# A change to a kernel

A Trainium2 kernel in raw Bass. Each change is traced through the code before it is run; then its result is given, and at the end why.

## The inputs

From the reference program:

~~~python
D_MODEL = 1024
BATCH = 1
SEQ = 256
DEPTH = 2
GRID_W = 64
D_MIX = D_MODEL
GROUP_W = D_MIX // 4
HEAD_DIM = 64
CONV_A_WIDTH = 31
GQA_HEADS = GROUP_W // HEAD_DIM
GQA_KV_HEADS = 2
CHUNK = 128
SGU_GROUPS = GROUP_W // HEAD_DIM
SGU_GROUP_DIM = GROUP_W // SGU_GROUPS
MLA_HEADS = GROUP_W // HEAD_DIM
MLA_Q_LORA = 3 * D_MODEL // 16
MLA_KV_LORA = D_MODEL // 8
MLA_NOPE = 64
MLA_ROPE = 32
MLA_V = GROUP_W // MLA_HEADS
Q_BLOCK = 128
ROPE_THETA = 10000.0
D_FF = 2816
FFN_CONV_WIDTH = 3
DEEPNORM_ALPHA = (2 * DEPTH) ** 0.25
DEEPNORM_BETA = (8 * DEPTH) ** -0.25
LN_EPS = 1e-5
RMS_EPS = 1e-6
SPLIT_SIZES = (2 * GROUP_W,
               GQA_HEADS * HEAD_DIM,
               GQA_KV_HEADS * HEAD_DIM,
               GQA_KV_HEADS * HEAD_DIM,
               2 * GROUP_W,
               MLA_Q_LORA,
               MLA_KV_LORA,
               MLA_ROPE)
D_IN_PROJ = sum(SPLIT_SIZES)
FFN_RESIDUAL = 0.5
SSD_HEADS = 16
SSD_HEAD_DIM = 64
SSD_GROUPS = 2
BLOCK = 128
def setup_inputs(seed=0):
    out = dict(first_inputs(seed))
    for name, value in second_inputs(seed + 1).items():
        if name != "x":
            out[name + "_2"] = value
    return out
def setup_inputs(seed=0):
    import zlib
    import numpy as np
    out = dict(_drawn_inputs(seed))
    spreads = {}
    factors = {'conv_a_b': 6.826,
     'ln_a_g': 8.0,
     'ln_a_b': 8.0,
     'qk_norm_q': 8.0,
     'qk_norm_k': 8.0,
     'sgu_ln_g': 8.0,
     'sgu_ln_b': 8.0,
     'sgu_b': 8.0,
     'mla_q_norm': 8.0,
     'mla_kv_norm': 8.0,
     'ffn_conv_b': 5.047,
     'mem_norm_2': 7.318,
     'mem_knorm_2': 8.0,
     'ssd_conv_b_2': 3.876,
     'attn_bqkv_2': 4.558,
     'attn_qnorm_2': 7.924,
     'attn_knorm_2': 8.0,
     'attn_sinks_2': 117.503,
     'attn_bo_2': 4.145,
     'xattn_norm_2': 8.0,
     'xattn_qnorm_2': 8.0}
    for name, (base, spread) in spreads.items():
        noise = np.random.default_rng([zlib.crc32(name.encode()), seed]).standard_normal(out[name].shape)
        drawn = base * np.exp(spread * noise) if base else spread * noise
        out[name] = __import__('jax').numpy.asarray(drawn.astype(out[name].dtype))
    for name, factor in factors.items():
        out[name] = (out[name] * factor).astype(out[name].dtype)
    return out
~~~

## The kernel

This version passes the check below. Parts that the changes do not touch are left out, as marked.

~~~python
from contextlib import ExitStack
import numpy as np
import concourse.bass as bass
from concourse import mybir
ALU = mybir.AluOpType
ACT = mybir.ActivationFunctionType
F32 = mybir.dt.float32
F32R = mybir.dt.float32r
AX_X = mybir.AxisListType.X
P = 128
T = 256
TT = T // P
D = 1024
KT = D // P
# ... lines 15 to 34 left out
PICK_ROWS = 80
# ... lines 36 to 170 left out
    def next(self, sem, k=1):
        key = id(sem)
        self.value[key] = self.value.get(key, 0) + k
        if self.turn is None:
            return self.value[key]
        assert key in self.per, "a semaphore that the loop doesn't declare"
        return self.turn * self.per[key] + self.value[key]
# ... lines 178 to 189 left out
    def claim(self, bank, name):
        self.fills[bank] += 1
        assert name not in self.of, name
        self.of[name] = (bank, self.fills[bank])
        return self.fills[bank]
# ... lines 195 to 228 left out
def mixed_block_kernel(nc, inp, consts, mem_dram, out, upto=None):
# ... lines 230 to 234 left out
    with ExitStack() as ctx:
        def sb(name, shape, dt=F32):
            return ctx.enter_context(nc.sbuf_tensor(name, shape, dt))
        def sem(name):
            return ctx.enter_context(nc.semaphore(name))
        bank = [ctx.enter_context(nc.psum_tensor(f"bank{b}", [P, HALF], F32)) for b in range(8)]
# ... lines 241 to 248 left out
        s_parts = sb("s_parts", [P, T], F32R)
        pick_parts = [a.rearrange("p a b t -> p (a b t)") for a in (act_hi, act_lo)]
        mix = sb("mix", [P, 2 * KT, T])
# ... lines 252 to 257 left out
        eps = sb("eps", [P, 4])
# ... lines 259 to 276 left out
        work = sb("work", [P, WORK])
        top = {}
        def carve(phase, *dims, at=None):
            n = int(np.prod(dims))
            a = top.get(phase, 0) if at is None else at
            assert a + n <= WORK, (phase, a + n)
            if at is None:
                top[phase] = a + n
            v = work[:, a:a + n]
            if len(dims) == 2:
                return v.rearrange("p (a b) -> p a b", a=dims[0])
            if len(dims) == 3:
                return v.rearrange("p (a b c) -> p a b c", a=dims[0], b=dims[1])
            return v
# ... lines 291 to 302 left out
        a_acc = carve("mixer", 2, T)
        g_raw = carve("mixer", 3, T)
        a_sq = g_raw[:, 0:2, :]
        a_sd = g_raw[:, 2, :]
# ... lines 307 to 327 left out
        m_qr = carve("mixer", T, at=3584)
        pair_prob = (prob, g_prob)
        g_dev = carve("mixer", 4, TT)
# ... lines 331 to 336 stand in the diff
        p_rsum = carve("mixer", 2, 2, TT)
        s_seg = carve("ssd", 2, HALF, at=0)
        s_m = carve("ssd", 8, TT * P, at=2048)
        s_z = carve("ssd", TT, D)
        s_x = carve("ssd", 12, T)
        s_xtok = carve("ssd", TT, D)
        s_xr = s_x[:, 0:8, :].rearrange("p (t a) b -> p t (a b)", t=TT)
# ... lines 344 to 346 left out
        s_xs = prob[:, :, :].rearrange("p a b -> p (a b)")
        p_u = carve("ssd", 2, POOL_PAD + T, at=1024)
        p_a = mix[:, 0:3, :].rearrange("p a b -> p (a b)")[:, 0:2 * (POOL_PAD + T)].rearrange("p (a b) -> p a b", a=2)
# ... lines 350 to 352 left out
        s_acst = carve("ssd", T, at=1568)
# ... lines 354 to 385 left out
        ident = con[:, cols["ident"][0]:cols["ident"][0] + P]
        def cst(name):
            a, w = cols[name]
            return con[:, a:a + w]
# ... lines 390 to 401 left out
        bank_full = [sem(f"bank_full{b}") for b in range(8)]
# ... lines 403 to 417 left out
        var_ready = sem("var_ready")
        center_ready = sem("center_ready")
        silu_ready = sem("silu_ready")
# ... lines 421 to 426 stand in the diff
        sq_ready = sem("sq_ready")
        sq_added = sem("sq_added")
        query_squared = sem("query_squared")
# ... lines 430 to 438 left out
        cpre_ready = sem("cpre_ready")
        xbc_ready = sem("xbc_ready")
        dt_step = sem("dt_step")
# ... lines 442 to 447 stand in the diff
        m_ready = sem("m_ready")
        xs_ready = sem("xs_ready")
        skip_ready = sem("skip_ready")
# ... lines 451 to 453 left out
        vec_step = sem("vec_step")
# ... lines 455 to 471 left out
        RESIDUAL |= {("mix", l): (f"m{l}.out", None) for l in range(2)}
        RESIDUAL |= {("ffn", l): (f"conv{l}", None) for l in range(2)}
        VALUES_SAVED = {key: 16 * (4 + n) for n, key in enumerate(VALUE_JOBS)}
# ... lines 475 to 477 left out
        ORDER = [(tt, h) for tt in range(TT) for h in range(2)]
# ... lines 479 to 546 left out
        def _(pe):
            seen = Count()
            mm = pe.matmul
            def claim(b, name):
                n = names.claim(b, name)
                if n >= 2:
                    pe.wait_ge(bank_drained[b], n - 1)
                return bank[b]
            def taken(name):
                b, n = names.of[name]
                pe.wait_ge(bank_drained[b], n)
# ... lines 558 to 905 left out
            def mixer(l):
# ... lines 907 to 921 left out
                mm(bank[5][:, 0:T], cst("mean64"), g_sq[:, 2, :], start=True, stop=True).then_inc(bank_full[5], 1)
# ... lines 923 to 937 left out
                mm(bank[4][:, :], cst("rot_q"), g_raw[:, 0:2, :], start=True, stop=True).then_inc(bank_full[4], 1)
# ... lines 939 to 943 left out
                for v in range(2):
                    ins = mm(bank[7][:, T * v:T * v + T], cst(f"rotdup{v}"), g_raw[:, 2, :], start=True, stop=True)
# ... lines 946 to 948 left out
                mm(bank[3][:, 0:T], cst("ones"), m_sq[:, 2, :], start=True, stop=True)
                for tt in range(TT):
                    dst = bank[3][:, T + tt:T + tt + 1]
                    mm(dst, m_sq[:, 0, P * tt:P * tt + P], cst("ones")[:, 0:1], start=True, stop=False)
                    ins = mm(dst, m_sq[0:64, 1, P * tt:P * tt + P], cst("ones")[0:64, 0:1], start=False, stop=True)
# ... lines 954 to 979 left out
                def turn_probs(p):
                    pe.wait_ge(prob_ready, seen.next(prob_ready))
                    for i in range(2):
                        claim(2 + i, f"{t}.p{p}{i}")
                        for s in range(TT):
                            for tt in range(TT):
                                dst = T * s + P * tt
                                src = T * tt + P * s
                                ins = pe.transpose(bank[2 + i][:, dst:dst + P], pair_prob[p % 2][:, i, src:src + P],
                                                   ident)
# ... lines 990 to 1012 left out
                def mean_a():
                    pe.wait_ge(conv_ready, seen.next(conv_ready))
                    claim(0, f"{t}.amean")
                    for j in range(2):
                        ins = mm(bank[0][:, 0:T], cst("mean256"), a_acc[:, j, :], start=j == 0, stop=j == 1)
                    ins.then_inc(bank_full[0], 1)
# ... lines 1019 to 1027 stand in the diff
                w = raw_weights(f"mla{l}")
                first = First()
                uq, uq2 = w[:, 0:384], w[0:64, 384:768]
                ukv, sw = w[:, 768:1280], w[:, 1280:1792]
                claim(4, f"{t}.sw")
                for g in range(4):
                    ins = first(pe.transpose(bank[4][:, P * g:P * g + P], sw[:, P * g:P * g + P], ident))
# ... lines 1035 to 1041 left out
                mm(bank[5][:, T:2 * T], cst("mla_dup")[64:96, :], m_kr[64:96, :], start=True, stop=True)
                up_project(bank[5][:, 0:T], lambda w: w[:, 256:384]).then_inc(bank_full[5], 1)
                claim(6, f"{t}.mrr")
                mm(bank[6][:, T:2 * T], cst("mla_rotdup")[64:96, :], m_kr[64:96, :], start=True, stop=True)
# ... lines 1046 to 1052 left out
                mm(bank[6][:, 0:T], cst("mla_rot"), m_qr, start=True, stop=True).then_inc(bank_full[6], 1)
# ... lines 1054 to 1074 left out
                for tt, h in ORDER:
# ... lines 1076 to 1085 left out
                rows_of(0, 1)
                outputs(2)
                mean_a()
# ... lines 1089 to 1099 stand in the diff
                finish_rows(f"{t}.out", out_unit(units, 3))
            def ssd():
                turned("mix_norm_20")
# ... lines 1103 to 1109 left out
                def turn_inputs(tt):
                    for h in range(2):
                        b = 2 + h
                        claim(b, f"sxt{tt}{h}")
                        for k in range(4):
                            ins = pe.transpose(bank[b][:, P * k:P * k + P],
                                               s_x[:, 4 * h + k, P * tt:P * tt + P], ident)
                        ins.then_inc(bank_full[b], 1)
                def cumulate():
                    pe.wait_ge(adt_ready, seen.next(adt_ready))
                    adt = s_dt[:, 6, :]
                    claim(0, "sacs")
                    mm(bank[0][:, 0:32], cst("upto"), adt, start=True, stop=True)
                    mm(bank[0][:, 32:64], cst("ones"), adt, start=True, stop=True)
                    for tt in range(TT):
                        ins = mm(bank[0][0:PICK_ROWS, 64 + P * tt:64 + P * tt + P], s_adt[:, tt, 0:PICK_ROWS],
                                 cst("upto"), start=True, stop=True)
                    ins.then_inc(bank_full[0], 1)
                def turn_keys():
                    claim(5, "sbt")
                    for g in range(2):
                        ins = pe.transpose(bank[5][:, P * g:P * g + P], s_x[:, 8 + g, 0:P], ident)
                    ins.then_inc(bank_full[5], 1)
                def products():
                    claim(6, "scb")
                    for g in range(2):
                        for tt in range(TT):
                            ins = mm(bank[6][:, T * g + P * tt:T * g + P * tt + P], s_x[:, 8 + g, P * tt:P * tt + P],
# ... lines 1138 to 1144 stand in the diff
                        claim(2 + g, f"sst{g}")
                        mm(bank[2 + g][:, :], s_btok[:, g, :], s_xs[:, HALF * g:HALF * g + HALF], start=True,
                           stop=True).then_inc(bank_full[2 + g], 1)
# ... lines 1148 to 1153 left out
                def rows(hp):
                    b = (0, 5)[hp % 2]
                    claim(b, f"srow{hp}")
                    for e in range(2):
                        h = 2 * hp + e
                        ins = mm(bank[b][:, T * e:T * e + T],
                                 pick_parts[h // 8][0:PICK_ROWS, P * (h % 8):P * (h % 8) + P],
                                 s_parts[0:PICK_ROWS, :], start=True, stop=True)
# ... lines 1162 to 1164 left out
                def outputs(g):
                    pe.wait_ge(m_ready, seen.next(m_ready, 4))
                    for tt in range(TT):
                        b = ((4, 3), (2, 3))[g][tt]
                        claim(b, f"syd{g}{tt}")
                        for h in range(8):
                            hh = 8 * g + h
                            ins = mm(bank[b][:, 64 * h:64 * h + 64], s_m[:, h, P * tt:P * tt + P],
                                     s_xr[:, tt, 64 * hh:64 * hh + 64], start=True, stop=True)
                        ins.then_inc(bank_full[b], 1)
                def pool_outputs():
                    w = raw_weights("pool").rearrange("p (a b) -> p a b", a=8)
                    first = First()
                    for k in range(4):
# ... lines 1179 to 1181 left out
                        src = mix[:, 8 + 2 * k:10 + 2 * k, :]
# ... lines 1183 to 1192 left out
                for tt in range(TT):
                    ins = pe.transpose(bank[0][:, 16 * tt:16 * tt + 16], s_acst[0:16, P * tt:P * tt + P],
                                       ident[0:16, 0:16])
# ... lines 1196 to 1218 left out
                pe.wait_ge(xr_ready, seen.next(xr_ready))
# ... lines 1220 to 1238 left out
            def swa():
# ... lines 1240 to 1243 left out
                def key_mean_squares():
                    pe.wait_ge(sq_ready, seen.next(sq_ready))
                    claim(3, "wms")
                    mm(bank[3][:, :], cst("mean64"), w_sq[:, 0:2, :], start=True, stop=True).then_inc(bank_full[3], 1)
# ... lines 1248 to 1374 left out
        def _(act):
            seen = Count()
            def step(ins):
                ins.then_inc(act_step, 1)
                act.wait_ge(act_step, seen.next(act_step))
            def full(name):
                b, n = names.of[name]
                act.wait_ge(bank_full[b], n)
                return bank[b]
            def taken(name):
                b, n = names.of[name]
                act.wait_ge(bank_drained[b], n)
            def drained(name, ins):
                ins.then_inc(bank_drained[names.of[name][0]], 1)
# ... lines 1389 to 1391 left out
            def split():
                q = split_next[0]
                split_next[0] += 1
                slot, value, begun, n = split_waits(q)
                act.wait_ge(landed[slot], value)
                if begun is not None:
                    act.wait_ge(unit_passed, begun)
                copy(w_hi[:, q % RING, 0:n], raw[:, slot, 0:n]).then_inc(hi_ready, 1)
# ... lines 1400 to 1405 left out
            def take_stream(tag, gain, bias=None):
                for k in range(KT):
# ... lines 1408 to 1411 left out
                    if bias is None:
                        act.activation(xt_hi[:, k, :], src, ACT.Identity, scale=gain(k),
                                       bias=0.0).then_inc(xhi_ready, 1)
# ... lines 1415 to 1425 left out
            def start():
# ... lines 1427 to 1430 left out
                for tt in range(TT):
                    step(act.activation(z[:, tt, :], memx[:, tt, :], ACT.Square, accum_out=st[:, tt:tt + 1]))
                    act.activation(st[:, 2 + tt:3 + tt], st[:, tt:tt + 1], ACT.Sqrt, scale=1.0 / D,
                                   bias=eps[:, 1:2]).then_inc(sd_ready, 1)
# ... lines 1435 to 1454 left out
                for tt in range(TT):
                    act.wait_ge(var_ready, seen.next(var_ready))
                    act.activation(sd[:, tt:tt + 1], mv[:, tt, 1:2], ACT.Sqrt, bias=eps[:, 0:1]).then_inc(sd_ready, 1)
# ... lines 1458 to 1474 left out
            def deviation(tag, h):
                b = full(f"{tag}.ms{h}")
                drained(f"{tag}.ms{h}", act.activation(x_sd[:, h, :], b[:, 0:T], ACT.Sqrt, bias=eps[:, 1:2]))
# ... lines 1478 to 1482 left out
            def norm(tag, l):
                if tag in ("mix", "ffn"):
                    for tt in range(TT):
                        act.wait_ge(var_ready, seen.next(var_ready))
                        act.activation(sd[:, tt:tt + 1], mv[:, tt, 1:2], ACT.Sqrt,
                                       bias=eps[:, 0:1]).then_inc(sd_ready, 1)
# ... lines 1489 to 1502 left out
                def deviations(t0, t1):
                    act.activation(sd[:, t0:t1], st[:, t0:t1], ACT.Sqrt, scale=1.0 / D,
                                   bias=eps[:, 1:2]).then_inc(sd_ready, 1)
# ... lines 1506 to 1581 left out
            def attention(heads, tag, behind={}):
                def result(h):
                    d = heads[h]
                    if d["last"]:
                        g = sum(e["last"] for e in heads[:h])
                        b = full(f"{tag}.o{g}")
                        if len(d["v"]) == 2:
                            drained(f"{tag}.o{g}", copy(mix[:, d["tile"]:d["tile"] + 2, :], b[:, :]))
                        else:
                            drained(f"{tag}.o{g}", copy(mix[:, d["tile"], :], b[:, 0:T]))
                for h, d in enumerate(heads):
                    act.wait_ge(max_ready, seen.next(max_ready))
                    b = full(f"{tag}.s{h}")
                    for t in range(TT):
                        at, n = d["at"][t], d["keys"][t]
                        scale = qscale[:, h, t:t + 1] if d["scale"] is None else d["scale"]
                        ins = act.activation(prob[:, h % 2, at:at + n], b[:, at:at + n], ACT.Exp,
                                             scale=scale, bias=nmax[:, h % 2, t:t + 1],
# ... lines 1600 to 1615 left out
            def mixer(l):
# ... lines 1617 to 1636 left out
                drained(f"{t}.kms", act.activation(g_sd[:, 2, :], k[:, 0:T], ACT.Sqrt, bias=eps[:, 1:2]))
                k = full(f"{t}.qss")
                drained(f"{t}.qss", act.activation(g_dev.rearrange("p a b -> p (a b)"), k[:, 0:8], ACT.Sqrt, scale=64.0,
                                                   bias=eps[:, 2:3]))
# ... lines 1641 to 1648 left out
                act.activation(m_sd[:, 1, :], b[:, 0:T], ACT.Sqrt, scale=1.0 / 128, bias=eps[:, 1:2])
                drained(f"{t}.cms", act.activation(m_dev[:, :], b[:, T:T + TT], ACT.Sqrt, scale=0.5, bias=eps[:, 3:4]))
                def exponentials(p, parts=(0, 1)):
                    if 0 in parts:
                        act.wait_ge(max_ready, seen.next(max_ready))
                    for i in parts:
                        b = full(f"{t}.s{p}{i}")
                        for tt in range(TT):
                            scale = g_qs[:, 2 * p + i, tt:tt + 1] if p < 2 else m_qs[:, tt:tt + 1]
                            ins = act.activation(pair_prob[p % 2][:, i, T * tt:T * tt + T], b[:, T * tt:T * tt + T],
                                                 ACT.Exp, scale=scale, bias=p_nmax[:, p % 2, i, tt:tt + 1],
# ... lines 1660 to 1670 left out
                    copy(act_hi[:, 0, p % 2, :], b[:, 0:T]).then_inc(rounded, 1)
                def squares_a():
                    taken(f"{t}.amean")
# ... lines 1674 to 1680 stand in the diff
                        ins = act.activation(mix[:, j, :], a_acc[:, j, :], ACT.Silu,
                                             scale=par_col("ln_a_g", 2 * l + j), bias=par_col("ln_a_b", 2 * l + j))
                    ins.then_inc(branch_a, 1)
# ... lines 1684 to 1703 left out
                act.activation(sd[:, 0:TT], mv[:, :, 1], ACT.Sqrt, bias=eps[:, 0:1]).then_inc(sd_ready, 1)
# ... lines 1705 to 1707 left out
                result(1)
                exponentials(2, (1,))
                exponentials(3)
# ... lines 1711 to 1721 stand in the diff
            def ssd():
                def pool_input(k):
                    b = full(f"sp{k}")
# ... lines 1725 to 1730 left out
                def turned_inputs(tt):
                    for h in range(2):
                        b = full(f"sxt{tt}{h}")
                        drained(f"sxt{tt}{h}", copy(s_xtok[:, tt, HALF * h:HALF * h + HALF], b[:, :]))
# ... lines 1735 to 1740 left out
                def squares(g):
                    for tt in range(TT):
                        act.wait_ge(y_ready, seen.next(y_ready))
                        i = 2 * tt + g
                        step(act.activation(s_xr[:, tt, HALF * g:HALF * g + HALF],
                                            s_xtok[:, tt, HALF * g:HALF * g + HALF],
                                            ACT.Square, accum_out=st[:, 8 + i:9 + i]))
                        act.activation(st[:, 16 + i:17 + i], st[:, 8 + i:9 + i], ACT.Sqrt,
                                       scale=1.0 / HALF, bias=eps[:, 1:2]).then_inc(sd_ready, 1)
                split()
                for j in range(6):
                    split()
                    b = full(f"sx{j}")
                    for e in range(2):
                        k = 2 * j + e
                        ins = act.activation(s_x[:, k, :], b[:, T * e:T * e + T], ACT.Identity,
                                             scale=par_col("ssd_conv_w_2", 36 + k), bias=par_col("ssd_conv_b_2", k))
# ... lines 1758 to 1761 left out
                drained("sdtt", copy(s_acst[0:16, :], b[0:16, 0:T]))
# ... lines 1763 to 1767 left out
                act.activation(s_dt[:, 2, :], s_dt[:, 1, :], ACT.Exp).then_inc(dt_exp, 1)
                act.wait_ge(dt_step, seen.next(dt_step))
                act.activation(s_dt[:, 4, :], s_dt[:, 3, :], ACT.Ln).then_inc(dt_exp, 1)
                pool_input(0)
                turned_inputs(0)
                split()
                pool_input(1)
# ... lines 1775 to 1781 stand in the diff
                pool_input(2)
                for g in range(2):
                    b = full(f"sst{g}")
# ... lines 1785 to 1806 left out
                for k in range(4):
                    b = full(f"spo{k}")
                    for j in range(2):
                        ins = act.activation(mix[:, 8 + 2 * k + j, :], b[:, T * j:T * j + T], ACT.Copy,
# ... lines 1811 to 1816 left out
                for b in (0, 2):
                    full(f"sy.t{b}")
                    for j in range(2):
                        k = 4 * (b // 2) + 2 * j
                        ins = act.activation(mix[:, k, :], bank[b][:, T * j:T * j + T], ACT.Identity,
# ... lines 1822 to 1827 left out
            def swa():
                def keys():
                    b = full("w4")
                    for i in range(2):
                        ins = act.activation(w_q[:, 8 + i, :], b[:, T * i:T * i + T], ACT.Identity,
                                             bias=par_col("attn_bqkv_2", 8 + i))
# ... lines 1834 to 1836 left out
                def key_deviation():
                    b = full("wms")
                    drained("wms", act.activation(w_sq[:, 0:2, :], b[:, :], ACT.Sqrt, bias=eps[:, 1:2]))
                def queries(j):
                    b = full(f"w{j}")
                    for i in range(2):
                        k = 2 * j + i
                        ins = act.activation(w_sq[:, 2 + 2 * (j % 2) + i, :], b[:, T * i:T * i + T], ACT.Square,
                                             bias=par_col("attn_bqkv_2", k))
                    ins.then_inc(sq_ready, 1)
                    for i in range(2):
                        k = 2 * j + i
                        ins = act.activation(w_q[:, k, :], b[:, T * i:T * i + T], ACT.Identity,
                                             scale=par_col("attn_qnorm_2"), bias=w_gained[:, k:k + 1])
                    drained(f"w{j}", ins)
                def deviations(j):
                    b = full(f"wss{j}")
                    part = w_sd[:, 2 * j:2 * j + (2 if j < 2 else 4), :, :].rearrange("p a b c -> p (a b c)")
                    drained(f"wss{j}", act.activation(part, b[:, 0:8 if j < 2 else 16], ACT.Sqrt, scale=64.0,
                                                      bias=eps[:, 2:3]))
                def exponentials(p):
                    act.wait_ge(max_ready, seen.next(max_ready))
                    for e in range(2):
                        for tt, n, at in ((0, P, 0), (1, T, P)):
                            part = w_prob[:, 2 * (p % 3) + e, at:at + n]
                            act.activation(part, part, ACT.Exp, scale=w_qs[:, p, e, tt:tt + 1],
                                           bias=w_nmax[:, p % 2, e, tt:tt + 1],
                                           accum_out=w_expsum[:, p % 2, e, tt:tt + 1])
                    for e in range(2):
                        ins = act.activation(w_sinkexp[:, p % 2, e, :], w_nmax[:, p % 2, e, :], ACT.Exp,
                                             bias=w_sink[:, 0, 2 * p + e:2 * p + e + 1])
# ... lines 1868 to 1920 left out
            def xattn(l):
# ... lines 1922 to 1932 left out
                act.activation(qscale[:, :, :], qscale[:, :, :], ACT.Sqrt).then_inc(sd_ready, 1)
# ... lines 1934 to 1939 left out
        def _(dve):
            seen = Count()
            def step(ins):
                ins.then_inc(vec_step, 1)
                dve.wait_ge(vec_step, seen.next(vec_step))
            def full(name):
                b, n = names.of[name]
                dve.wait_ge(bank_full[b], n)
                return bank[b]
            def taken(name):
                b, n = names.of[name]
                dve.wait_ge(bank_drained[b], n)
            def drained(name, ins):
                ins.then_inc(bank_drained[names.of[name][0]], 1)
            def stt(out, in0, scalar, in1, op0, op1):
                return dve.scalar_tensor_tensor(out=out, in0=in0, scalar=scalar, in1=in1, op0=op0, op1=op1)
            def tt_(out, in0, in1, op):
                return dve.tensor_tensor(out=out, in0=in0, in1=in1, op=op)
            def spread(ap, n):
                return ap.unsqueeze(1).broadcast_to([ap.shape[0], n, ap.shape[1]])
            def over(ap, n):
                return ap.unsqueeze(2).broadcast_to([ap.shape[0], ap.shape[1], n])
# ... lines 1962 to 1965 left out
            def split():
                q = split_next[0]
                split_next[0] += 1
                slot, _, _, n = split_waits(q)
                dve.wait_ge(hi_ready, q + 1)
                tt_(w_lo[:, q % RING, 0:n], raw[:, slot, 0:n], w_hi[:, q % RING, 0:n].bitcast(F32),
                    ALU.subtract).then_inc(unit_split, 1)
            def split_half(i):
                q = split_next[0]
                slot, n = split_waits(q)[0], UNIT // 2
                dve.wait_ge(hi_ready, q + 1)
                part = slice(n * i, n * i + n)
                ins = tt_(w_lo[:, q % RING, part], raw[:, slot, part], w_hi[:, q % RING, part].bitcast(F32), ALU.subtract)
                if i:
                    ins.then_inc(unit_split, 1)
                    split_next[0] += 1
            def split_in_loop(tag, k, turn):
# ... lines 1983 to 1985 left out
                tt_(w_lo[:, q % RING, :], raw[:, slot, :], w_hi[:, q % RING, :].bitcast(F32),
                    ALU.subtract).then_inc(unit_split, 1)
            def split_operand(side, src):
                step(dve.tensor_copy(act_hi[:, side, :, :], src))
                tt_(act_lo[:, side, :, :], src, act_hi[:, side, :, :].bitcast(F32),
                    ALU.subtract).then_inc(act_split, 1)
# ... lines 1992 to 2004 left out
            def take_stream(tag, gain, biased=False):
                if biased:
                    for pair in range(4):
# ... lines 2008 to 2014 left out
                        tt_(xt_lo[:, part, :], xt_raw[:, part, :], xt_hi[:, part, :].bitcast(F32),
                            ALU.subtract).then_inc(xlo_ready, 1)
# ... lines 2017 to 2051 left out
            def start():
# ... lines 2053 to 2059 left out
                for tt in range(TT):
                    dve.wait_ge(sd_ready, seen.next(sd_ready))
                    step(dve.reciprocal(rs[:, tt:tt + 1], st[:, 2 + tt:3 + tt]))
# ... lines 2063 to 2106 left out
            def norm(tag, l):
                if tag in ("mix", "ffn"):
# ... lines 2109 to 2113 left out
            def layer_norm(tag, l):
# ... lines 2115 to 2118 left out
                def normed(tt, c0, n):
                    dve.tensor_scalar(z[:, tt, c0:c0 + n], x[:, tt, c0:c0 + n], mv[:, tt, 0:1], rs[:, tt:tt + 1],
                                      ALU.subtract, ALU.mult).then_inc(z_ready, 1)
# ... lines 2122 to 2131 left out
                stats_of(1, 1)
                aggregate(1)
                normed(0, 0, D)
# ... lines 2135 to 2140 stand in the diff
                    dve.wait_ge(wide_in, 32 * 5)
                    dve.wait_ge(z_ready, seen.next(z_ready, 3))
                    for tt in range(TT):
# ... lines 2144 to 2158 left out
            def deferred_norm(tag, l):
# ... lines 2160 to 2172 left out
                dve.reciprocal(rcol[:, :], sd[:, 0:TT]).then_inc(row_ready, 1)
# ... lines 2174 to 2179 left out
            def ffn(kind, l):
                tag = f"{kind}.{l}"
                def first_gate():
                    b = full(f"{tag}.g0")
                    drained(f"{tag}.g0", tt_(f_gate[:, 0, :, :], two(b[:, :]), spread(rb[:, :], 2), ALU.mult))
# ... lines 2185 to 2201 left out
                def gate(c, turn):
                    add_halves(f_gate, "g", c, turn)
                    halves_added("g", c, turn)
                    tt_(f_gate[:, c % 2, :, :], f_gate[:, c % 2, :, :], spread(rb[:, :], 2),
# ... lines 2206 to 2292 left out
            def mixer(l):
# ... lines 2294 to 2340 left out
                drained(f"{t}.qrot", tt_(g_t[:, :, :], two(b[:, :]), spread(cst("rope_sin"), 2), ALU.mult))
                tt_(g_q[:, :, :], g_raw[:, 0:2, :], spread(cst("rope_cos"), 2), ALU.mult)
                b = full(f"{t}.krot")
                drained(f"{t}.krot", tt_(g_sd[:, 0:2, :], two(b[:, :]), spread(cst("rope_sin"), 2), ALU.mult))
                b = full(f"{t}.kdup")
                drained(f"{t}.kdup", tt_(g_k[:, :, :], two(b[:, :]), spread(cst("rope_cos"), 2), ALU.mult))
# ... lines 2347 to 2350 left out
                dve.reciprocal(g_qs[:, :, :], g_dev[:, :, :])
                taken(f"{t}.cms")
                dve.reciprocal(m_qs[:, :], m_dev[:, :])
                step(dve.reciprocal(m_sd[:, 1, :], m_sd[:, 1, :]))
# ... lines 2355 to 2357 left out
                def maxima(p):
# ... lines 2359 to 2363 left out
                    factor = g_qs[:, 2 * p:2 * p + 2, :] if p < 2 else spread(m_qs[:, :], 2)
                    stt(p_nmax[:, slot, :, :], p_rmax[:, slot, :, :], -1.0, factor, ALU.mult,
                        ALU.mult).then_inc(max_ready, 1)
                def finish(p):
# ... lines 2368 to 2370 left out
                    step(dve.reciprocal(p_rsum[:, slot, :, :], p_expsum[:, slot, :, :]))
# ... lines 2372 to 2376 left out
                def value_stats():
# ... lines 2378 to 2386 left out
                    for tt in range(TT):
                        step(stt(c_s[:, tt, :], c_s[:, tt, :], mv[:, tt, 0:1], sgu_ln[:, 0, :], ALU.subtract, ALU.mult))
                def value_norm():
                    dve.wait_ge(sd_ready, seen.next(sd_ready))
                    step(dve.reciprocal(rs[:, 0:TT], sd[:, 0:TT]))
# ... lines 2392 to 2394 left out
                def latent_rope():
                    b = full(f"{t}.mrr")
                    drained(f"{t}.mrr", tt_(m_t[:, :, :], two(b[:, :]), spread(cst("mla_sin"), 2), ALU.mult))
                    b = full(f"{t}.mr")
                    drained(f"{t}.mr", tt_(m_r[:, :, :], two(b[:, :]), spread(cst("mla_cos"), 2), ALU.mult))
# ... lines 2400 to 2402 left out
                def low_half(p):
                    dve.wait_ge(rounded, seen.next(rounded))
                    drained(f"{t}.o{p}", tt_(act_lo[:, 0, p % 2, :], bank[2][:, 0:T],
                                             act_hi[:, 0, p % 2, :].bitcast(F32), ALU.subtract))
                def gate_c():
                    b = full(f"{t}.c")
                    dve.wait_ge(small_in, SMALL_AT[t])
                    drained(f"{t}.c", tt_(g_t[:, :, :].rearrange("p j (n c) -> p j n c", n=TT),
                                          b[:, :].rearrange("p (j n c) -> p j n c", j=2, n=TT),
                                          sgu_b[:, :, :].unsqueeze(2).broadcast_to([P, 2, TT, P]), ALU.add))
                    taken(f"{t}.c")
                    step(tt_(mix[:, 4:6, :], g_t[:, :, :], c_u[:, :, :], ALU.mult))
# ... lines 2415 to 2424 stand in the diff
                    if u >= 2:
                        dve.wait_ge(unit_passed, place[f"out{l}.{OUT_ORDER[u - 2]}"][0] + 2)
                    k = 2 * OUT_ORDER[u]
                    split_operand(u % 2, mix[:, k:k + 2, :])
# ... lines 2429 to 2438 left out
                low_half(0)
# ... lines 2440 to 2444 left out
                low_half(1)
                finish(2)
                split()
                maxima(3)
# ... lines 2449 to 2466 stand in the diff
                for j in range(6):
                    split()
                    b = full(f"sx{j}")
# ... lines 2470 to 2483 left out
                drained("sdt", tt_(two(s[0]), two(b[:, 0:32]), spread(s_head[:, 0, :], 2), ALU.add))
                taken("sdt")
                stt(s[1], s[0], -1.0, s[0], ALU.mult, ALU.min).then_inc(dt_step, 1)
                dve.wait_ge(dt_exp, seen.next(dt_exp))
                dve.tensor_scalar(s[3], s[2], 1.0, None, ALU.add).then_inc(dt_step, 1)
                dve.wait_ge(dt_step, 2)
                stt(s[11], s[3], 1.0, s[2], ALU.subtract, ALU.subtract)
                step(dve.reciprocal(s[10], s[3]))
                step(tt_(s[11], s[11], s[10], ALU.mult))
                dve.wait_ge(dt_exp, seen.next(dt_exp))
                step(tt_(s[4], s[4], s[11], ALU.subtract))
                step(stt(s[5], s[0], 0.0, s[4], ALU.max, ALU.add))
                step(dve.memset(s_adt[:, :, :], 0.0))
                step(stt(two(s[6]), two(s[5]), -1.0, spread(s_head[:, 1, :], 2), ALU.mult, ALU.mult))
                dve.tensor_copy(s_adt.rearrange("p t (i c) -> p t i c", i=3)[:, :, :, 0:16],
# ... lines 2499 to 2528 stand in the diff
                        dve.wait_ge(m_ready, hp - 1)
                    for e in range(2):
                        h = 2 * hp + e
                        for tt in range(TT):
                            at = T * e + P * tt
                            ins = stt(s_seg[:, hp % 2, at:at + P], b[:, at:at + P], s[7][:, 16 * tt + h:16 * tt + h + 1],
                                      cst("after_mask"), ALU.subtract, ALU.add)
                    drained(f"srow{hp}", ins)
                def product(hp):
                    dve.wait_ge(seg_exp, seen.next(seg_exp))
                    e = 2 * (hp % 4)
                    tt_(s_m[:, e:e + 2, :], two(s_seg[:, hp % 2, :]), spread(s_cb[:, hp // 4, :], 2),
                        ALU.mult).then_inc(m_ready, 1)
                def across():
                    for g in range(2):
                        b = full(f"syo{g}")
                        drained(f"syo{g}", tt_(prob[:, g, :].rearrange("p (h c) -> p h c", c=64),
                                               b[:, :].rearrange("p (h c) -> p h c", c=64),
                                               over(s[9][:, 16 + 8 * g:24 + 8 * g], 64), ALU.mult))
                    for g in range(2):
                        taken(f"syo{g}")
                    step(tt_(s_xtok[:, 1, :], s_xtok[:, 1, :], prob[:, :, :].rearrange("p a b -> p (a b)"), ALU.add))
                def half(tt, g):
                    return s_xtok[:, tt, HALF * g:HALF * g + HALF]
# ... lines 2553 to 2562 left out
                def normalize(g):
                    for tt in range(TT):
                        i = 2 * tt + g
                        dve.wait_ge(sd_ready, seen.next(sd_ready))
                        step(dve.reciprocal(rs[:, i:i + 1], st[:, 16 + i:17 + i]))
# ... lines 2568 to 2571 left out
                def operand(u):
# ... lines 2573 to 2580 left out
                    split_operand(u % 2, mix[:, k:k + 2, :])
# ... lines 2582 to 2630 left out
            def swa():
# ... lines 2632 to 2673 left out
                def low_half(p):
                    dve.wait_ge(rounded, seen.next(rounded))
                    drained(f"w.o{p}", tt_(act_lo[:, p // 2 % 2, p % 2, :], bank[2][:, 0:T],
                                           act_hi[:, p // 2 % 2, p % 2, :].bitcast(F32), ALU.subtract))
# ... lines 2678 to 2718 left out
            def xattn(l):
# ... lines 2720 to 2735 left out
                dve.sem_inc(qsum_ready, 1)
# ... lines 2737 to 2748 left out
        def _(pool):
            seen = Count()
            def step(ins):
                ins.then_inc(pool_step, 1)
                pool.wait_ge(pool_step, seen.next(pool_step))
            def full(name):
                b, n = names.of[name]
                pool.wait_ge(bank_full[b], n)
# ... lines 2757 to 2760 left out
            def apply_wide(next_load, z_count, behind):
# ... lines 2762 to 2771 left out
                pool.sem_inc(wide_used, 1)
# ... lines 2773 to 2832 left out
            def mixer(l):
# ... lines 2834 to 2846 left out
                pool.sem_inc(wide_used, 1)
                load_wide(inp["ln_mix_g"][l], inp["ln_mix_b"][l])
            def ssd():
                full("sx0")
                pool.wait_ge(wide_in, 32 * WIDE_PICK)
                for half, part in enumerate(pick_parts):
                    pool.tensor_copy(part[0:PICK_ROWS, :], wide[0:PICK_ROWS, half, :]).then_inc(pick_ready, 1)
# ... lines 2854 to 2858 left out
                def skip():
                    pool.wait_ge(small_in, SMALL_AT["ssd"])
                    pool.wait_ge(xr_ready, 1)
# ... lines 2862 to 2866 left out
                for k, w in enumerate(POOL_WINDOWS):
# ... lines 2868 to 2883 left out
                    pool.tensor_tensor(out=mix[:, 8 + 2 * k:10 + 2 * k, :], in0=bufs[0][:, :, POOL_PAD:],
                                       in1=p_u[:, :, POOL_PAD:], op=ALU.subtract).then_inc(pool_ready, 1)
# ... lines 2886 to 3046 left out
~~~

## The check

Each version is built for the chip and then run in the instruction-level simulator with its race detector on. The run must end, and the outputs must be finite and agree with the reference within bounds. A version can fail by a data race, a semaphore race, a deadlock, NaN or inf, wrong values, a read of memory that it has not written, or a refusal by the build. The simulator fills memory that was never written with NaN and refuses most reads of bytes that still belong to an earlier tile.

## Change 1, to the kernel above

~~~diff
--- before.py
+++ after.py
@@ -331,6 +331,8 @@
         g_qs = carve("mixer", 4, TT)
         m_dev = carve("mixer", TT)
         m_qs = carve("mixer", TT)
+        a_dev = carve("mixer", TT)
+        a_rs = carve("mixer", TT)
         p_rmax = carve("mixer", 2, 2, TT)
         p_nmax = carve("mixer", 2, 2, TT)
         p_expsum = carve("mixer", 2, 2, TT)
@@ -421,6 +423,7 @@
         gate_scaled = sem("gate_scaled")
         half_copied = sem("half_copied")
         conv_ready = sem("conv_ready")
+        ars_ready = sem("ars_ready")
         asq_ready = sem("asq_ready")
         anorm_ready = sem("anorm_ready")
         branch_a = sem("branch_a")
@@ -442,6 +445,7 @@
         dt_exp = sem("dt_exp")
         adt_ready = sem("adt_ready")
         parts_ready = sem("parts_ready")
+        sums_taken = sem("sums_taken")
         pick_ready = sem("pick_ready")
         xr_ready = sem("xr_ready")
         seg_exp = sem("seg_exp")
@@ -1019,9 +1023,18 @@
                 def variance_a():
                     pe.wait_ge(asq_ready, seen.next(asq_ready))
                     claim(1, f"{t}.avar")
-                    for j in range(2):
-                        ins = mm(bank[1][:, 0:T], cst("mean256"), a_sq[:, j, :], start=j == 0, stop=j == 1)
+                    for tt in range(TT):
+                        for j in range(2):
+                            ins = mm(bank[1][:, tt:tt + 1], a_sq[:, j, P * tt:P * tt + P], cst("mean256")[:, 0:1],
+                                     start=j == 0, stop=j == 1)
                     ins.then_inc(bank_full[1], 1)
+                def spread_a():
+                    pe.wait_ge(ars_ready, seen.next(ars_ready))
+                    claim(0, f"{t}.ars")
+                    for tt in range(TT):
+                        ins = mm(bank[0][:, P * tt:P * tt + P], a_rs[:, tt:tt + 1].broadcast_to([P, P]), ident,
+                                 start=True, stop=True)
+                    ins.then_inc(bank_full[0], 1)
                 pe.wait_ge(rot_ready, seen.next(rot_ready))
                 scores(0)
                 pair_tm(f"in{l}.5", 7, f"{t}.sv")
@@ -1089,11 +1102,13 @@
                 rows_of(1, 0)
                 turn_probs(3)
                 rows_of(1, 1)
+                variance_a()
                 outputs(3)
-                variance_a()
                 rows_of = out_unit(units, 2, (f"{t}.o2",))
-                for tt, h in ORDER:
+                for i, (tt, h) in enumerate(ORDER):
                     rows_of(tt, h, (0,))
+                    if i == 1:
+                        spread_a()
                 taken(f"{t}.o3")
                 for tt, h in ORDER:
                     rows_of(tt, h, (1,))
@@ -1138,7 +1153,6 @@
                                      s_x[:, 10 + g, P * tt:P * tt + P], start=True, stop=True)
                     ins.then_inc(bank_full[6], 1)
                 def states():
-                    taken("sacs")
                     taken("sbt")
                     pe.wait_ge(xs_ready, seen.next(xs_ready))
                     for g in range(2):
@@ -1674,7 +1688,7 @@
                     act.activation(a_sq[:, :, :], a_acc[:, :, :], ACT.Square).then_inc(asq_ready, 1)
                 def deviation_a():
                     b = full(f"{t}.avar")
-                    drained(f"{t}.avar", act.activation(a_sd[:, :], b[:, 0:T], ACT.Sqrt, bias=eps[:, 0:1]))
+                    drained(f"{t}.avar", act.activation(a_dev[:, :], b[:, 0:TT], ACT.Sqrt, bias=eps[:, 0:1]))
                 def activate_a():
                     act.wait_ge(anorm_ready, seen.next(anorm_ready))
                     for j in range(2):
@@ -1711,11 +1725,11 @@
                 turned_pair(2)
                 split()
                 result(2)
+                split()
+                squares_a()
                 turned_pair(3)
-                squares_a()
+                deviation_a()
                 result(3)
-                deviation_a()
-                split()
                 activate_a()
                 split()
                 split()
@@ -1775,7 +1789,7 @@
                 turned_inputs(1)
                 b = full("sbt")
                 drained("sbt", copy(s_btok[:, :, :], b[:, 0:2 * P]))
-                taken("sacs")
+                act.wait_ge(sums_taken, 2)
                 act.activation(s_dt[:, 9, :], s_dt[:, 7, :], ACT.Exp)
                 act.activation(s_dt[:, 8, :], s_dt[:, 8, :], ACT.Exp).then_inc(dt_exp, 1)
                 split()
@@ -2135,6 +2149,8 @@
                 inverse(1)
                 normed(1, 0, HALF)
                 normed(1, HALF, HALF)
+                if tag == "mix":
+                    split_half(1)
                 take_stream(f"{tag}{l}", None, biased=True)
                 late_split()
                 if (tag, l) == ("ffn", 1):
@@ -2415,10 +2431,15 @@
                 def center_a():
                     b = full(f"{t}.amean")
                     drained(f"{t}.amean", tt_(a_acc[:, :, :], a_acc[:, :, :], spread(b[:, 0:T], 2), ALU.subtract))
+                def invert_a():
+                    taken(f"{t}.avar")
+                    dve.reciprocal(a_rs[:, :], a_dev[:, :]).then_inc(ars_ready, 1)
                 def scale_a():
-                    taken(f"{t}.avar")
-                    step(dve.reciprocal(a_sd[:, :], a_sd[:, :]))
-                    tt_(a_acc[:, :, :], a_acc[:, :, :], spread(a_sd[:, :], 2), ALU.mult).then_inc(anorm_ready, 1)
+                    b = full(f"{t}.ars")
+                    ins = tt_(a_acc[:, :, :], a_acc[:, :, :], spread(b[:, 0:T], 2), ALU.mult)
+                    drained(f"{t}.ars", ins)
+                    taken(f"{t}.ars")
+                    dve.sem_inc(anorm_ready, 1)
                 def operand(u, *what):
                     for w in what:
                         taken(f"{t}.{w}")
@@ -2449,18 +2470,19 @@
                 more_taps(27, 2)
                 dve.memset(st[:, 34:35], 0.0).then_inc(conv_ready, 1)
                 finish(3)
+                center_a()
+                low_half(2)
+                split()
                 step(bias_rows(0))
-                low_half(2)
-                split()
-                center_a()
                 gain_rows(1)
+                invert_a()
                 low_half(3)
                 bias_rows(1).then_inc(x_done, 1)
                 scale_a()
                 split()
                 dve.wait_ge(branch_a, l + 1)
                 operand(3)
-                split()
+                split_half(0)
                 split_late.append(True)
             def ssd():
                 split()
@@ -2499,30 +2521,31 @@
                                 two(s[6]).unsqueeze(2).broadcast_to([P, TT, 3, 16])).then_inc(adt_ready, 1)
                 split()
                 b = full("sacs")
-                step(dve.tensor_copy(s[7], b[:, 0:32]))
-                tt_(s[8], b[:, 32:64], s[7], ALU.subtract)
-                step(dve.tensor_copy(s_parts[0:PICK_ROWS, :], b[0:PICK_ROWS, 64:64 + T]))
-                drained("sacs", tt_(s_acst[0:PICK_ROWS, :], b[0:PICK_ROWS, 64:64 + T],
-                                    s_parts[0:PICK_ROWS, :].bitcast(F32), ALU.subtract))
+                dve.tensor_copy(s[7], b[:, 0:32]).then_inc(sums_taken, 1)
+                dve.wait_ge(sums_taken, 1)
+                tt_(s[8], b[:, 32:64], s[7], ALU.subtract).then_inc(sums_taken, 1)
+                for tt in range(TT):
+                    for h in range(2):
+                        taken(f"sxt{tt}{h}")
+                def scaled_inputs(tt):
+                    return tt_(s_xr[:, tt, :].rearrange("p (h c) -> p h c", c=64),
+                               s_xtok[:, tt, :].rearrange("p (h c) -> p h c", c=64),
+                               over(s[5][:, 16 * tt:16 * tt + 16], 64), ALU.mult)
+                step(scaled_inputs(0))
+                dve.wait_ge(dt_exp, seen.next(dt_exp))
+                tt_(s_xs.rearrange("p (h c) -> p h c", c=64), s_xr[:, 0, :].rearrange("p (h c) -> p h c", c=64),
+                    over(s[8][:, 0:16], 64), ALU.mult).then_inc(xs_ready, 1)
+                sums = bank[0][0:PICK_ROWS, 64:64 + T]
+                step(dve.tensor_copy(s_parts[0:PICK_ROWS, :], sums))
+                drained("sacs", tt_(s_acst[0:PICK_ROWS, :], sums, s_parts[0:PICK_ROWS, :].bitcast(F32), ALU.subtract))
                 taken("sacs")
-                dve.tensor_copy(s_parts[32:64, :], s_acst[32:64, :])
-                step(dve.tensor_copy(s_parts[64:PICK_ROWS, :], s_acst[64:PICK_ROWS, :]))
-                tt_(s_parts[64:PICK_ROWS, :], s_acst[64:PICK_ROWS, :], s_parts[64:PICK_ROWS, :].bitcast(F32),
+                step(dve.tensor_copy(s_parts[0:48, :], s_acst[0:48, :]))
+                tt_(s_parts[0:16, :], s_acst[0:16, :], s_parts[0:16, :].bitcast(F32),
                     ALU.subtract).then_inc(parts_ready, 1)
                 b = full("scb")
                 drained("scb", dve.tensor_copy(s_cb[:, :, :], two(b[:, :])))
-                for tt in range(TT):
-                    for h in range(2):
-                        taken(f"sxt{tt}{h}")
-                for tt in range(TT):
-                    ins = tt_(s_xr[:, tt, :].rearrange("p (h c) -> p h c", c=64),
-                              s_xtok[:, tt, :].rearrange("p (h c) -> p h c", c=64),
-                              over(s[5][:, 16 * tt:16 * tt + 16], 64), ALU.mult)
-                ins.then_inc(xr_ready, 1)
+                scaled_inputs(1).then_inc(xr_ready, 1)
                 dve.wait_ge(xr_ready, seen.next(xr_ready))
-                dve.wait_ge(dt_exp, seen.next(dt_exp))
-                tt_(s_xs.rearrange("p (h c) -> p h c", c=64), s_xr[:, 0, :].rearrange("p (h c) -> p h c", c=64),
-                    over(s[8][:, 0:16], 64), ALU.mult).then_inc(xs_ready, 1)
                 def exponent(hp):
                     b = full(f"srow{hp}")
                     if hp >= 2:
~~~

### Trace

1. Hunks in order.
 - Two `carve("mixer", TT)` views, `a_dev` and `a_rs`, move the later mixer carves by 4 floats.
 - New semaphores `ars_ready` and `sums_taken`.
 - PE `variance_a` writes bank 1 columns 0:2; new `spread_a` fills bank 0.
 - PE order: `variance_a` before `outputs(3)`; `spread_a` after two `rows_of` calls of unit 2.
 - PE `states` loses `taken("sacs")`.
 - ACT `deviation_a` writes `a_dev`; one `split()` and `squares_a` move earlier; the ssd wait becomes `sums_taken` 2.
 - DVE `layer_norm` gains `split_half(1)`; `invert_a` is new; `scale_a` reads bank 0; `center_a` moves up; the last `split()` becomes `split_half(0)`.
 - DVE ssd: scaled inputs come earlier and the row groups of `s_parts` change places.

2. `variance_a`: for tt=0 the stationary operand is `a_sq[:, j, 0:128]` and the moving one `cst("mean256")[:, 0:1]`. Column 0 of bank 1 gets the mean over 2x128 channels for 128 tokens; tt=1 fills column 1. Does the second `start` spoil column 0? The Trainium skill's PSUM page says it clears bits, not data, and group 0 is already complete. Shape [128,2] matches `a_dev` and `b[:, 0:TT]`.

3. `spread_a`: out[m,n] = sum over k of a_rs[k,tt] * ident[k,n] = a_rs[n,tt], so each partition holds the row 1/sd. The stationary operand has free step 0 and its partitions stay in dim 0, a plain access pattern; the multiplication by identity keeps the values. `scale_a` then has one SBUF and one PSUM input, the form `center_a` has.

4. Writers and readers. ACT writes `a_dev` with a drain of avar; `invert_a` does `taken(avar)`, then the reciprocal increments `ars_ready`; PE waits for it. `claim(0)` waits for amean's drain, made by `center_a`. `scale_a` drains ars, waits `taken`, then `sem_inc(anorm_ready)`, so ACT sees a finished `a_acc`. Its read of `a_acc` after `center_a` is ordered through amean, squares, avar. These accesses are ordered.

5. Does bank 0 hold an output accumulation when `spread_a` claims it? `mean_a` already claims bank 0 between `rows_of(0, 1)` and `rows_of(1, 0)`, so the row accumulators of that unit are elsewhere. Where unit 2 accumulates is in the omitted `out_unit`; its rows continue the same output sums.

6. Cycle in the mixer? DVE now runs finish(3), `center_a`, low_half(2), split. `center_a` needs `mean_a`, which follows `outputs(2)` and comes before `turn_probs(3)`, the first step needing o2's bank 2 drained. ACT runs result(2), split, `squares_a` (needs amean drained), turned_pair(3), `deviation_a`. PE runs turn_probs(3), rows_of(1,1), `variance_a`, `outputs(3)`. DVE then runs `invert_a`, low_half(3), `scale_a`. Each waits on something earlier.

7. Does `spread_a` sit behind a split that DVE makes only after `scale_a`? `rows_of` of unit 2 needs unit 2's low half. In the old order, DVE's split after low_half(2) followed `outputs(2)`, itself behind unit 1's `rows_of(0, 1)`. So unit 1 was split earlier, and the split after low_half(2) is unit 2 or a later one. It still stands before `scale_a`. No cycle.

8. The moved ACT split: can its `unit_passed` wait need PE beyond `variance_a`? Call the four tail splits A1..A4. Old A4 stood before ACT's layer norm work, so it could need at most unit 3 begun, that is, unit 2 passed. A2 is two units lower, so it needs at most unit 0 passed, given by unit 1 begun. Unit 1 is already running before `mean_a`. For the raw slot, A1 is split by DVE after low_half(2), which does not need squares. This closes for the ring.

9. `split_half(0)` then `split_half(1)`: the first writes half of `w_lo[q % RING]` without advancing `split_next`; the second, after `normed(1, HALF, HALF)`, writes the rest and increments `unit_split`. Between them stand lines 2115 to 2131, partly omitted; a full split there would break q, and none is printed. The total is unchanged. PE first needs this unit with the new normalized stream, and `take_stream` is later. If it is a raw buffer of two slots, ACT's A4 needs the unit two earlier, which the split after `scale_a` releases. The slot count is omitted.

10. ssd sums: `s[7]` increments `sums_taken` to 1, DVE waits 1, `s[8]` makes it 2, ACT waits 2. One producer, increments separated by a wait, so only the intended increment meets each. The name "sacs" can be claimed once, so absolute values suit. ACT then exponentiates `s[9]` and `s[8]` and increments `dt_exp`, which DVE awaits before `s_xs`.

11. DVE waits for all four sxt drains before draining sacs. Is there a cycle? ACT makes turned_inputs(1) and sbt before its `sums_taken` wait, and those need PE transposes into banks 2, 3 and 5. A claim of bank 0 by PE in between would block; the call order (lines 1179 to 1218) and the sp banks are omitted. Printed claims of bank 0 after sacs are the `rows`, which need `parts_ready` anyway.

12. `scaled_inputs(0)` overwrites `s_x[:, 0:4]`. Every transpose of `s_x[:, 0:8]` has finished, since sxt00 to sxt11 are drained. `s[5]` was stepped. `step` covers the read by `s_xs`; `s_xs` increments `xs_ready` for PE. `scaled_inputs(1)` increments `xr_ready` once, so pool and PE see both halves. The removed `taken("sacs")` guarded no operand of `states`; `rows(0)` reclaims bank 0 through `claim`.

13. Does the new `s_parts` order change values? Old rows: 0:16 high, 32:48 middle, 64:80 low. New: all 80 get high; `s_parts[0:48]` gets the rounded remainder; 0:16 becomes remainder minus rounding, low. So 64:80 high, 32:48 middle, 0:16 low. The old sum needed equal pick weights for the three groups, so the permutation keeps it. Rows 16:32 and 48:64 come from zeroed columns of `s_adt`, finite zeros. The bank is read before drain, and `taken("sacs")` plus `step` order the copies; the starts are 0, a legal start.

14. Space: 4 floats per partition; the total of `WORK` is omitted, and growth is small. Two more semaphores are little beside the 256 on the core, of which some are reserved.

15. No fault follows from the printed lines. The riskiest new access is PE's read of `a_rs` and the bank 0 fill, closed by `pe.wait_ge(ars_ready, ...)` and `claim(0, f"{t}.ars")`. The remaining doubt is a deadlock through the omitted ssd claim order or raw slot count. The forecast is a pass.

Verdict before the run: it passes the check (chance of passing: 77 in 100).

### Result

The version passed the check. It also gave the right result on a Trainium2 chip.

## Why change 1 passed

A near version failed with a data race:

~~~text
RaceCondition: Single-core race (core 0)
WRITE(work) without proper synchronization with prior op READ(work) which is PE instruction #5757, but this WRITE is only synchronized with PE instructions through #5756.
Prior Instruction I-3690 :  PE Matmult wait:S[bank_drained2]>=54 out=[dt.float32@bank2_set:[[512, 128], [1, 128]]] in=[dt.float32@con_set:[[3296, 128], [1, 128]], dt.float32@work_set+8320:[[15104, 128], [1, 128]]] start_tensor_calc=True stop_tensor_calc=True is_transpose=True tile_size=(128, 128) tile_position=(0, 0) 
[cut]
~~~

From that version to this one:

~~~diff
--- before.py
+++ after.py
@@ -2525,7 +2525,8 @@
                 dve.wait_ge(sums_taken, 1)
                 tt_(s[8], b[:, 32:64], s[7], ALU.subtract).then_inc(sums_taken, 1)
-                def scaled_inputs(tt):
+                for tt in range(TT):
                     for h in range(2):
                         taken(f"sxt{tt}{h}")
+                def scaled_inputs(tt):
                     return tt_(s_xr[:, tt, :].rearrange("p (h c) -> p h c", c=64),
                                s_xtok[:, tt, :].rearrange("p (h c) -> p h c", c=64),
~~~

The easiest break is `scaled_inputs(0)`. `s_xr` is `s_x[:, 0:8, :]` regrouped, so its tt=0 half is `s_x[:, 0:4, :]` with all 256 tokens. PE's `turn_inputs(1)`, h=0, transposes `s_x[:, 4 * h + k, P * tt:P * tt + P]`, which is tokens 128 to 255 of the same four tiles. Writing the tt=0 output therefore needs the h=0 transposes of tt=1 finished too. The passing version runs `taken(f"sxt{tt}{h}")` for all four names before the first `scaled_inputs` call. A drain follows ACT's wait for the full bank, hence follows the transposes.

The near version kept the `h` loop inside `scaled_inputs(tt)`, so its first call waited only for `sxt00` and `sxt01`. The message reports a WRITE to `work` against PE instruction #5757, with synchronization only through #5756. The read is a transpose into bank 2 without an offset, which fits k=0 of `sxt10`. The printed part of the message does not name the writer, but the repair only moves the waits for `sxt10` and `sxt11` ahead of DVE's `scaled_inputs(0)`, the write to those tiles that lacked them.

The deciding rule comes from the code's aliasing and the message: when one engine overwrites a shared buffer that another engine reads, it needs a wait that covers every reader of those bytes. The old code took all four drains before either half, which protected it.

The trace in hindsight. The forecast was right. Step 12 decided it: it says `scaled_inputs(0)` overwrites `s_x[:, 0:4]` and closes this with the drains of `sxt00` to `sxt11`, the exact place of the near version's race. Step 15 ranked the `a_rs` and bank 0 accesses as riskier. 

Steps 5, 7, 8, 9 and 11 rested partly on left-out lines: the accumulator banks, `split_waits`, the "raw buffer of two slots" and the ssd claim order. Step 13 inferred equal pick weights from an unprinted table, and step 14 left the total of `WORK` open. The result settles the doubts about deadlock, space and values for this version.

To carry over. When a wait for several readers is split so that part of an in-place output can be written earlier, map that part back to the aliased input. Wait for every reader of those bytes, since the output's halves may cut the buffer along another axis than the reads.
